# Start of the first layer's feed-forward up-projection: ordering and slot rotation of the formed weight blocks, the last token block's turn, and one copy's timing in the recurrence

A Trainium2 kernel in Tile, reviewed for correctness before it was run.

## The reference

~~~python
import jax, jax.numpy as jnp
from jax import lax
import numpy as np
D_MODEL = 1024
BATCH = 1
SEQ = 1024
DEPTH = 2
N_MIXERS = 2
N_A_LAYERS = (DEPTH + 1) // 2
N_B_LAYERS = DEPTH // 2
HGRN_EXPAND = 128
HGRN_HEADS = D_MODEL // HGRN_EXPAND
HGRN_HEAD_K = HGRN_EXPAND
HGRN_HEAD_V = D_MODEL // HGRN_HEADS
HGRN_CHUNK = 32
CONV_WIDTH = 31
D_FF = 4 * D_MODEL
DEEPNORM_ALPHA = (2.0 * DEPTH) ** 0.25
DEEPNORM_BETA = (8.0 * DEPTH) ** -0.25
LN_EPS = 1e-5
RMS_EPS = 1e-6
GATE_EPS = 1e-6
kernel_name = "hgrn2_conformer_interleaved_deepnorm"
def layer_norm(x, g, b):
    x32 = x.astype(jnp.float32)
    mu = jnp.mean(x32, axis=-1, keepdims=True)
    var = jnp.mean(jnp.square(x32 - mu), axis=-1, keepdims=True)
    y = (x32 - mu) * lax.rsqrt(var + LN_EPS) * g.astype(jnp.float32) + b.astype(jnp.float32)
    return y.astype(x.dtype)
def chunkwise_gated_recurrence(q, k, v, b):
    C = q.shape[-2]
    causal = jnp.tril(jnp.ones((C, C), dtype=bool))[:, :, None]
    def step(S, inp):
        qc, kc, vc, bc = inp
        diff = bc[..., :, None, :] - bc[..., None, :, :]
        decay = jnp.where(causal, jnp.exp(jnp.where(causal, diff, 0.0)), 0.0)
        scores = jnp.einsum('bhtd,bhsd,bhtsd->bhts', qc, kc, decay)
        o = (jnp.einsum('bhts,bhsv->bhtv', scores, vc)
             + jnp.einsum('bhtd,bhdv->bhtv', qc * jnp.exp(bc), S))
        b_last = bc[..., -1:, :]
        S = (jnp.exp(b_last)[..., 0, :, None] * S
             + jnp.einsum('bhsd,bhsv->bhdv', kc * jnp.exp(b_last - bc), vc))
        return S, o
    S0 = jnp.zeros(q.shape[1:3] + (q.shape[-1], v.shape[-1]), jnp.float32)
    _, o = lax.scan(step, S0, (q, k, v, b))
    return o
def hgrn2_mixer(h, w_in, lb, norm_g, w_out):
    B_, S_, D = h.shape
    H, dk, dv, C = HGRN_HEADS, HGRN_HEAD_K, HGRN_HEAD_V, HGRN_CHUNK
    nC = S_ // C
    proj = h @ w_in
    q, fz, v, g = jnp.split(proj, 4, axis=-1)
    q = jax.nn.silu(q.astype(jnp.float32))
    lb32 = lb.astype(jnp.float32)
    f = lb32 + (1.0 - lb32) * jax.nn.sigmoid(fz.astype(jnp.float32))
    log_f = jnp.log(jnp.maximum(f, GATE_EPS))
    k = 1.0 - f
    def to_chunks(t, d):
        return t.astype(jnp.float32).reshape(B_, nC, C, H, d).transpose(1, 0, 3, 2, 4)
    qc, kc, vc = to_chunks(q, dk), to_chunks(k, dk), to_chunks(v, dv)
    bc = jnp.cumsum(to_chunks(log_f, dk), axis=-2)
    o = chunkwise_gated_recurrence(qc, kc, vc, bc)
    o = o.transpose(1, 0, 3, 2, 4).reshape(B_, S_, H, dv)
    o = o * lax.rsqrt(jnp.mean(jnp.square(o), axis=-1, keepdims=True) + RMS_EPS)
    o = o * norm_g.astype(jnp.float32).reshape(H, dv)
    o = o.reshape(B_, S_, D) * jax.nn.silu(g.astype(jnp.float32))
    return o.astype(h.dtype) @ w_out
def conformer_conv_mixer(h, w_pw1, b_pw1, w_dw, b_dw, ln_g, ln_b, w_pw2, b_pw2):
    u = h @ w_pw1 + b_pw1
    a, gate = jnp.split(u, 2, axis=-1)
    u = a * jax.nn.sigmoid(gate)
    u = lax.conv_general_dilated(
        u, w_dw[:, None, :].astype(u.dtype), window_strides=(1,), padding=[(CONV_WIDTH - 1, 0)],
        dimension_numbers=('NWC', 'WIO', 'NWC'), feature_group_count=D_MODEL) + b_dw
    u = jax.nn.silu(layer_norm(u, ln_g, ln_b))
    return u @ w_pw2 + b_pw2
def setup_inputs(seed: int = 0) -> dict:
    key = jax.random.key(seed)
    ks = jax.random.split(key, 20)
    D, F, K = D_MODEL, D_FF, CONV_WIDTH
    beta = DEEPNORM_BETA
    def nrm(k, shape, scale):
        return jax.random.normal(k, shape, jnp.float32) * scale
    x = nrm(ks[0], (BATCH, SEQ, D), 1.0)
    ln_mix_g = 1.0 + nrm(ks[1], (DEPTH, D), 0.02)
    ln_mix_b = nrm(ks[2], (DEPTH, D), 0.02)
    ln_ffn_g = 1.0 + nrm(ks[3], (DEPTH, D), 0.02)
    ln_ffn_b = nrm(ks[4], (DEPTH, D), 0.02)
    ffn_w1 = nrm(ks[5], (DEPTH, D, F), D ** -0.5 * beta)
    ffn_w2 = nrm(ks[6], (DEPTH, F, D), F ** -0.5 * beta)
    col_scale = jnp.concatenate([jnp.ones((2 * D,), jnp.float32), jnp.full((D,), beta, jnp.float32),
                                 jnp.ones((D,), jnp.float32)])
    a_w_in = nrm(ks[7], (N_A_LAYERS, D, 4 * D), D ** -0.5) * col_scale
    a_lb_logits = nrm(ks[8], (N_A_LAYERS, D), 0.5)
    a_norm_g = 1.0 + nrm(ks[9], (N_A_LAYERS, D), 0.02)
    a_w_out = nrm(ks[10], (N_A_LAYERS, D, D), D ** -0.5 * beta)
    b_w_pw1 = nrm(ks[11], (N_B_LAYERS, D, 2 * D), D ** -0.5)
    b_b_pw1 = nrm(ks[12], (N_B_LAYERS, 2 * D), 0.02)
    b_w_dw = nrm(ks[13], (N_B_LAYERS, K, D), K ** -0.5)
    b_b_dw = nrm(ks[14], (N_B_LAYERS, D), 0.02)
    b_ln_g = 1.0 + nrm(ks[15], (N_B_LAYERS, D), 0.02)
    b_ln_b = nrm(ks[16], (N_B_LAYERS, D), 0.02)
    b_w_pw2 = nrm(ks[17], (N_B_LAYERS, D, D), D ** -0.5 * beta)
    b_b_pw2 = nrm(ks[18], (N_B_LAYERS, D), 0.02)
    return {"x": x, "ln_mix_g": ln_mix_g, "ln_mix_b": ln_mix_b, "ln_ffn_g": ln_ffn_g, "ln_ffn_b": ln_ffn_b,
            "ffn_w1": ffn_w1, "ffn_w2": ffn_w2,
            "a_w_in": a_w_in, "a_lb_logits": a_lb_logits, "a_norm_g": a_norm_g, "a_w_out": a_w_out,
            "b_w_pw1": b_w_pw1, "b_b_pw1": b_b_pw1, "b_w_dw": b_w_dw, "b_b_dw": b_b_dw,
            "b_ln_g": b_ln_g, "b_ln_b": b_ln_b, "b_w_pw2": b_w_pw2, "b_b_pw2": b_b_pw2}
def reference(x, ln_mix_g, ln_mix_b, ln_ffn_g, ln_ffn_b, ffn_w1, ffn_w2,
              a_w_in, a_lb_logits, a_norm_g, a_w_out,
              b_w_pw1, b_b_pw1, b_w_dw, b_b_dw, b_ln_g, b_ln_b, b_w_pw2, b_b_pw2):
    lb_soft = jax.nn.softmax(a_lb_logits.astype(jnp.float32), axis=0)
    lb_all = jnp.cumsum(lb_soft, axis=0) - lb_soft[0]
    for i in range(DEPTH):
        j = i // N_MIXERS
        if i % N_MIXERS == 0:
            mix = hgrn2_mixer(x, a_w_in[j], lb_all[j], a_norm_g[j], a_w_out[j])
        else:
            mix = conformer_conv_mixer(x, b_w_pw1[j], b_b_pw1[j], b_w_dw[j], b_b_dw[j],
                                       b_ln_g[j], b_ln_b[j], b_w_pw2[j], b_b_pw2[j])
        x = layer_norm(DEEPNORM_ALPHA * x + mix, ln_mix_g[i], ln_mix_b[i])
        ff = jnp.square(jax.nn.relu(x @ ffn_w1[i])) @ ffn_w2[i]
        x = layer_norm(DEEPNORM_ALPHA * x + ff, ln_ffn_g[i], ln_ffn_b[i])
    return x
_drawn_inputs = setup_inputs
def setup_inputs(seed=0):
    import zlib
    import numpy as np
    out = dict(_drawn_inputs(seed))
    spreads = {}
    factors = {'a_norm_g': 8.0,
     'b_b_pw1': 8.0,
     'b_b_dw': 7.133,
     'b_ln_g': 8.0,
     'b_ln_b': 8.0,
     'b_b_pw2': 4.16}
    for name, (base, spread) in spreads.items():
        noise = np.random.default_rng([zlib.crc32(name.encode()), seed]).standard_normal(out[name].shape)
        drawn = base * np.exp(spread * noise) if base else spread * noise
        out[name] = __import__('jax').numpy.asarray(drawn.astype(out[name].dtype))
    for name, factor in factors.items():
        out[name] = (out[name] * factor).astype(out[name].dtype)
    return out
~~~

## The kernel before

This version deadlocked:

~~~text
DeadlockException: Deadlock detected!
Tile dr_7201 (needed by I-7250, InstDMACopy from kernel.py::67) is waiting for a slot of tag 'ring_66_270' of pool 'space' (bufs=1); live tiles on the bytes of that tag's free slots: raw_5048.
Tile dr_7202 (needed by I-7253, InstDMACopy from kernel.py::67) is waiting for a slot of tag 'ring_66_271' of pool 'space' (bufs=1); live tiles on the bytes of that tag's free slots: raw_5049.
Tile dr_7199 (needed by I-7241, InstDMACopy from kernel.py::67) is waiting for a slot of tag 'ring_66_268' of pool 'space' (bufs=1); live tiles on the bytes of that tag's free slots: raw_5046.
Tile sum_5052 (needed by I-5071, InstTensorTensor from kernel.py::157) is waiting for a slot of tag 'ring_66_230' of pool 'space' (bufs=1); live tiles on the bytes of that tag's free slots: y_4471.
Tile dr_7200 (needed by I-7247, InstDMACopy from kernel.py::67) is waiting for a slot of tag 'ring_66_269' of pool 'space' (bufs=1); live tiles on the bytes of that tag's free slots: raw_5047.
Tile hr_5061 (needed by I-5208, InstActivation from kernel.py::1038) is waiting for a slot of tag 'ring_66_239' of pool 'space' (bufs=1); live tiles on the bytes of that tag's free slots: y_4471.
Tile hr_5062 (needed by I-5210, InstActivation from kernel.py::1038) is waiting for a slot of tag 'ring_66_240' of pool 'space' (bufs=1); live tiles on the bytes of that tag's free slots: xl_4787.
[cut]
~~~

Parts that the change does not touch are left out, as marked.

~~~python
from contextlib import ExitStack
from math import prod
import concourse.bass as bass
import concourse.tile as tile
from concourse import mybir
from concourse.masks import make_identity
F32 = mybir.dt.float32
F32R = mybir.dt.float32r
I32 = mybir.dt.int32
AF = mybir.ActivationFunctionType
ALU = mybir.AluOpType
PSUM = bass.MemoryType.PSUM
P = 128
D = 1024
S = 1024
KB = D // P
H = 8
HT = 512
NTB = HT // P
TAPS = 31
PAD = TAPS - 1
NFC = 8
NEAR = 2
ALPHA = 4.0 ** 0.25
LN_EPS = 1e-5
RMS_EPS = 1e-6
GATE_EPS = 1e-6
QSCALE = 2.0**-30
NRM, LB, BPW1, BDW, CLG, CLB, TAP = 0, 8, 16, 32, 40, 48, 56
NPAR = TAP + KB * TAPS
KBYTES = 220
PAIRS = [("q", 0), ("q", 1), ("q", 2), ("q", 3), ("g", 0), ("q", 4), ("q", 5), ("q", 6), ("g", 1), ("q", 7), ("g", 2), ("g", 3)]
NPOOL = (12, 11)
SEQ = "P00 P01 P02 P03 P04 P05 P06 P07 P10 P11 P12 P13 N0 P14 F0 P15 S0 P16 P17 UA0 UA1 E2 E3 N1 E4 F1 E5 E6 S1 E7 UB0 UB1 L2 L3 L4 L5 L6 L7"
ORDER = (1, 2, 6, 5, 7, 3, 4)
LATER = (6, 5, 3, 7, 4)
# ... lines 37 to 42 left out
class Slots:
    def __init__(self, nc, vector, slots, raws=None, spare=None, rate=0, when=()):
        self.nc, self.vector, self.slots, self.raws = nc, vector, slots, raws
        self.queue, self.todo, self.behind = [], [], []
        self.spare, self.rate, self.when, self.made = spare, rate, when, 0
    def plan(self, aps):
        self.todo.extend(aps)
    def split(self, slot, raw, c=slice(None)):
        self.nc.scalar.copy(out=slot[:, 0, c], in_=raw[:, c])
        self.vector.tensor_tensor(out=slot[:, 1, c], in0=raw[:, c], in1=slot[:, 0, c].bitcast(F32), op=ALU.subtract)
    def load(self, pieces=1):
        src, slot = self.todo.pop(0), self.slots()
        self.queue.append(slot)
        if isinstance(src, tuple):
# ... lines 57 to 59 left out
            return
        raw = self.raws() if self.raws else slot[:, 1].bitcast(F32)
        if self.behind:
            self.nc.gpsimd.tensor_copy(out=raw[:, :1], in_=self.behind.pop())
        step = 1024 // pieces
        for i in range(pieces):
            c = slice(i * step, (i + 1) * step)
            self.nc.sync.dma_start(out=raw[:, c], in_=src[:, c])
            self.split(slot, raw, c)
            yield
        self.count(slot)
    def count(self, slot):
        if self.spare:
            self.made += 1
            if self.made in self.when and self.made * self.rate // 8 > (self.made - 1) * self.rate // 8:
                self.spare(slot[:, 1, :1].bitcast(F32))
    def ahead(self, n):
        while self.todo and len(self.queue) < n:
            for _ in self.load():
                pass
    def take(self, n=1):
        self.ahead(n)
        got, self.queue = self.queue[:n], self.queue[n:]
        return got
class Forms(Slots):
    def __init__(self, nc, vector, slots, raws, sums, spare=None, rate=0, when=()):
        super().__init__(nc, vector, slots, raws, spare, rate, when)
        self.sums = sums
    def form(self, raw):
        slot = self.slots()
        self.split(slot, raw)
        self.queue.append(slot)
        self.count(slot)
    def add(self, x, y, out=None):
        out = self.sums() if out is None else out
        self.added = self.vector.tensor_tensor(out=out, in0=x, in1=y, op=ALU.add)
        return out
    def unit(self, aps, skip=0):
        a = []
        for ap in aps:
            a.append(self.raws())
            self.nc.sync.dma_start(out=a[-1], in_=ap)
        for x in a[skip:2]:
            self.form(x)
            yield
        s1 = self.add(a[2], a[3])
        s2 = self.add(s1, a[0])
        self.form(s2)
        yield
        self.form(s1)
        yield
        s2 = self.add(s2, a[1], s2)
        self.form(self.add(a[0], a[2], a[2]))
        yield
        self.form(s2)
        yield
        self.form(a[3])
        yield
    def ahead(self, n):
        while self.todo and len(self.queue) < n:
            units = self.todo[0]
            if isinstance(units[0], tuple):
                units = self.todo[0] = [self.unit(*u) for u in units]
            if all([next(u, units) is None for u in units]):
                continue
            self.todo.pop(0)
class LateForms(Forms):
    turned = True
    def unit(self, aps):
        a = []
        for ap in aps:
            a.append(self.raws())
            self.nc.sync.dma_start(out=a[-1], in_=ap)
        self.add(a[0], a[2], a[0])
# ... lines 134 to 158 left out
WAIT = object()
class Background:
# ... lines 161 to 163 left out
    def pump(self):
        now = self.pe[0] - self.margin
        while True:
            busy = False
            for jobs, clock in ((self.pooled, self.pool), (self.jobs, self.dve)):
# ... lines 169 to 198 left out
def body(ctx, tc, d, out):
    nc = tc.nc
    cst = ctx.enter_context(tc.tile_pool(name="cst", bufs=1))
    stat = ctx.enter_context(tc.tile_pool(name="stat", bufs=4))
    dram = ctx.enter_context(tc.tile_pool(name="dram", bufs=1, space=bass.MemoryType.DRAM))
    space = ctx.enter_context(tc.tile_pool(name="space", bufs=1)).ring(KBYTES * 1024)
    banks = ctx.enter_context(tc.tile_pool(name="ps", bufs=1, space=PSUM)).tile([P, 8, HT], F32, name="ps")
    edge = [0]
    def view(kb, shape, dt=F32, name="t"):
        at, top = int(kb * 1024), KBYTES * 1024
        if at < edge[0]:
            if edge[0] < top:
                space.tile([P, (top - edge[0]) // 4], F32, name="gap")
            edge[0] = 0
        if at > edge[0]:
            space.tile([P, (at - edge[0]) // 4], F32, name="gap")
        edge[0] = at + (prod(shape) + 7) // 8 * 32
        return space.tile([P, *shape], dt, name=name)
    def ring(kbs, shape, name, dt=F32):
        return Ring([view(kb, shape, dt, name) for kb in kbs])
    def run(kb, n, size):
        return [kb + i * size for i in range(n)]
    def slots(kbs, name):
        return ring(kbs, (2, 1024), name, F32R)
    def raws(kbs, name="raw"):
        return ring(kbs, (1024,), name)
    def bank(ids):
# ... lines 226 to 246 left out
    def aux():
        return rings["aux"]().rearrange("p (a b) -> p a b", a=NTB)
    def product(ps, parts, start=True):
        n = len(parts)
        for i, ((lh, ll), (rh, rl)) in enumerate(parts):
# ... lines 252 to 274 left out
    par = cst.tile([P, NPAR], F32, name="par")
    ident = cst.tile([P, P], F32, name="ident")
    wide_t, rows = (HT,), (NTB, P)
    XF, VS, VO = {}, {}, {}
    x00, x10, x01, x11, t6 = [view(kb, (4, HT), F32, "xr") for kb in run(112, 5, 8)]
    a0, a1, a2, a3, s5 = [view(kb, (2, 1024), F32, "vr") for kb in run(152, 5, 8)]
    vd = [[dram.tile([P, NTB, HT], F32, name=f"vd{m}{n}") for n in range(2)] for m in range(2)]
# ... lines 282 to 294 left out
    def block_sums(name, layer, c, after=None, gap=0, adds=None):
        t = sums[name, layer, c] = dram.tile([4, P, 1024], F32, name=f"sum_{name}{layer}{c}")
        v, w = t.rearrange("a p n -> p a n"), d[name][layer, c].rearrange("a p n -> p a n")
        queue = nc.sync if after is not None else nc.gpsimd
        if adds is not None:
            def copies(rows, after):
                nc.sync.dma_start(out=t[0:4:2, rows.start, 0:1], in_=after)
                queue.dma_start(out=v[rows, 0:2], in_=w[rows, 0:4:2])
# ... lines 303 to 319 left out
    def sum_set(of):
        name, layer, c = of
        t = sums[of] = dram.tile([4, P, 1024], F32, name=f"sum_{name}{layer}{c}")
        v, w = t.rearrange("a p n -> p a n"), d[name][layer, c].rearrange("a p n -> p a n")
        def copy(k):
            return lambda: nc.gpsimd.dma_start(out=v[:, 2 * k : 2 * k + 2], in_=w[:, 0 : 4 - 2 * k : 2 - k])
        def chained(i):
# ... lines 327 to 338 left out
    def sum_pieces(name, layer, c):
        t = sums[name, layer, c] = dram.tile([4, P, 1024], F32, name=f"sum_{name}{layer}{c}")
        v, w = t.rearrange("a p n -> p a n"), d[name][layer, c].rearrange("a p n -> p a n")
        def copy(i, q):
            def go(after):
                nc.sync.dma_start(out=t[i : i + 1, 0, 0:1], in_=after)
                nc.sync.dma_start(out=v[:, i], in_=w[:, q])
# ... lines 346 to 421 left out
    nhalf = cst.tile([P, 8], F32, name="nhalf")
    nc.gpsimd.memset(nhalf, -0.5)
    qs = cst.tile([P, 1], F32, name="qs")
# ... lines 425 to 456 left out
    sm = cst.tile([P, 4, H], F32, name="sm")
    lb, oml, nrm = cst.tile([P, H], F32, name="lb"), cst.tile([P, H], F32, name="oml"), cst.tile([P, H], F32, name="nrm")
    def bounds():
# ... lines 460 to 462 left out
        vector.tensor_tensor(out=sm[:, 3], in0=sm[:, 1], in1=sm[:, 2], op=ALU.mult)
        vector.tensor_tensor(out=lb, in0=sm[:, 3], in1=sm[:, 3], op=ALU.subtract)
        vector.tensor_scalar(out=oml, in0=lb, scalar1=-1.0, scalar2=1.0, op0=ALU.mult, op1=ALU.add)
        vector.tensor_scalar(out=nrm, in0=par[:, NRM : NRM + H], scalar1=1.0 / QSCALE, scalar2=None, op0=ALU.mult)
# ... lines 467 to 472 left out
    od = [[dram.tile([P, HT], F32, name=f"od{h}{n}") for n in range(2)] for h in range(H)]
    zd = [dram.tile([P, H, HT], F32, name=f"zd{n}") for n in range(2)]
    fs = ring((152, 156, 128, 132), (2, HT), "fs", F32R)
    free = [view(kb, wide_t, F32, "pr") for kb in run(112, 5, 2)]
    total = view(122, wide_t, F32, "total")
    made, blocks_of, at_block, at_form = [], {}, [0], [0]
# ... lines 479 to 484 left out
    def make_form(wait=1):
# ... lines 486 to 495 left out
        def low():
            vector.tensor_tensor(out=lo, in0=raw, in1=hi.bitcast(F32), op=ALU.subtract)
            if i == 2:
                plus(b[0], b[0], b[2])
# ... lines 500 to 506 left out
        def high():
            nc.scalar.copy(out=hi, in_=raw)
            later(wait, low)
        high()
# ... lines 511 to 513 left out
    def mul(o, a, b):
        vector.tensor_tensor(out=o, in0=a, in1=b, op=ALU.mult)
    def cutout(t, at, dims):
        return bass.AP(tensor=t.tensor, offset=t.offset + at, ap=[t.ap[0], *dims])
    def load_values(i, at=None):
# ... lines 519 to 521 left out
    def recurrence(h):
        B = qk[h]
        Q, K = B[:, 0], B[:, 1]
        n2 = 2 * HT
        F, T = p1("f"), p1("T")
# ... lines 527 to 534 left out
            mul(totals[2 * n], t[:, 0], t[:, 1])
        def scale(n):
            nb = n2 // (2 * n)
            o, step = cutout(Q, n, [[n2 - n, 2], [2 * n, nb], [1, n]]), 4 if n == 4 else 1
            mul(o, o, cutout(totals[n], 0, [[step, 2], [2 * step, nb], [0, n]]))
        def levels(i, a, b):
            for s in range(0, n2, 32):
                c, r = divmod(s, P)
                tensor.matmul(level_ps[r : r + 32, c, 32 * i : 32 * i + 32], a[:, s : s + 32], b[:, s : s + 32], start=True, stop=True)
        def put(i):
            near = mask[:, i : i + 1, :].to_broadcast([P, 2 * NTB, 32]).bitcast(I32)
            vector.copy_predicated(blocks, near, level_ps[:, :, 32 * i : 32 * i + 32])
        def lay(r):
            nc.scalar.copy(out=A[r : r + 32, :, r : r + 32], in_=blocks[r : r + 32])
        def far(r):
            nc.scalar.copy(out=A[r : r + 32, :, r + 32 :], in_=level_ps[r : r + 32, :, r + 32 :])
        vector.tensor_scalar(out=F, in0=K, scalar1=GATE_EPS, scalar2=None, op0=ALU.max)
        later(1, lambda: nc.scalar.activation(K, K, AF.Identity, bias=qs, scale=-QSCALE))
        yield
        pairs, kpairs, kfours = F.rearrange("p (b s) -> p b s", s=2), K.rearrange("p (b s) -> p b s", s=2), K.rearrange("p (b s) -> p b s", s=4)
        mul(kpairs[:, :, 0], kpairs[:, :, 0], pairs[:, :, 1])
        mul(pairs[:, :, 1], pairs[:, :, 1], pairs[:, :, 0])
        yield
        mul(kfours[:, :, :2], kfours[:, :, :2], fours[:, :, 3:].to_broadcast([P, 2 * P, 2]))
        mul(fours[:, :, 2:], fours[:, :, 2:], fours[:, :, 1:2].to_broadcast([P, 2 * P, 2]))
        mul(Q, Q, F)
        yield
        rt, kd = p1("rt"), p1("kd")
        other, mine = [[n2 - 4, 2], [8, P], [1, 4]], [[n2 + 4, 2], [8, P], [1, 4]]
        vector.reciprocal(rt, totals[4])
        nc.scalar.copy(out=cutout(kd, 4, other), in_=cutout(B, 4, other))
        yield
        mul(cutout(kd, 0, mine), cutout(B, 0, mine), cutout(rt, 0, [[1, 2], [2, P], [0, 4]]))
        scale(4)
        yield
        total(4)
        total(8)
        yield
        levels(1, K, Q)
        levels(0, kd[:, 1], kd[:, 0])
        total(16)
        later(1, lambda: (scale(8), put(1)))
        yield
        total(32)
        later(1, lambda: put(0))
        yield
        if h == H - 1:
            load_values(2 * h, F[:, :HT].rearrange("p (a b) -> p a b", a=NTB))
        levels(2, K, Q)
        total(64)
        later(1, lambda: (scale(16), put(2)))
        yield
        for n in (32, 64):
            for s in range(0, n2, 2 * n):
                c, r = divmod(s, P)
                for q in range(0, n, 32):
                    tensor.matmul(level_ps[r + q : r + q + 32, c, r + n : r + 2 * n], K[:, s + q : s + q + 32], Q[:, s + n : s + 2 * n], start=True, stop=True)
            if n == 32:
                later(1, lambda: scale(32))
                later(2, lambda: [lay(r) for r in range(0, P, 32)])
                yield
# ... lines 596 to 603 left out
        kt = p1("kt")
        later(1, lambda: [nc.scalar.copy(out=kt[:, c], in_=out_ps[:, c]) for c in (slice(NTB), slice(NTB, nk))])
        if h == H - 1:
            load_values(2 * h + 1, F[:, HT:].rearrange("p (a b) -> p a b", a=NTB))
# ... lines 608 to 610 left out
        def settle(half):
            ss = stat.tile([P, 2, 4], F32, tag="ss", name="ss")
# ... lines 613 to 641 left out
        def outer(cs):
            for c in cs:
                tensor.matmul(state_ps[:, c % NTB], kt[:, c, :], values(c), start=True, stop=True)
        def chain(cs):
            for c in cs:
# ... lines 647 to 652 left out
        def attend(cs):
            for c in cs:
                tensor.matmul(out_ps[:, c, :], A[:, c, :], values(c), start=True, stop=c == 0)
                if c:
                    tensor.matmul(out_ps[:, c, :], Q[:, c * P : (c + 1) * P], states[c], start=False, stop=True)
        outer(range(NTB))
        later(1, lambda: chain(range(NTB)))
# ... lines 660 to 675 left out
    LAG = 9
# ... lines 677 to 687 left out
    def evacuate(p, i, st, ps):
# ... lines 689 to 702 left out
        def gated_key(src, scale):
            K = qk[j][:, 1, part]
# ... lines 705 to 877 left out
    def split(hi, lo, ps, scale=None):
        if scale is None:
            nc.scalar.copy(out=hi, in_=ps)
            return vector.tensor_tensor(out=lo, in0=ps, in1=hi.bitcast(F32), op=ALU.subtract)
        else:
            nc.scalar.activation(hi, ps, AF.Copy, scale=scale)
            vector.scalar_tensor_tensor(out=lo, in0=ps, scalar=scale, in1=hi.bitcast(F32), op0=ALU.mult, op1=ALU.subtract)
    def vec(kb, name, layer):
        t = view(kb, (D,), F32, name)
# ... lines 887 to 892 left out
    def rstd_of(bs):
        mv = stat.tile([P, 5], F32, tag="mv", name="mv")
# ... lines 895 to 898 left out
    def moments(yt):
        bs = stat.tile([P, 2, 6], F32, tag="bs", name="bs")
# ... lines 901 to 904 left out
    def act_norm(yt, g, b, junk, behind=None):
        if behind is not None:
            nc.gpsimd.tensor_copy(out=junk[:, :1], in_=behind)
        m = stat.tile([P, 5], F32, tag="mv", name="mv")
        nc.scalar.activation(junk, yt, AF.Copy, accum_out=m[:, 0:1])
# ... lines 910 to 915 left out
    def norm(yt, g, b):
        mu, rs = moments(yt)
        vector.scalar_tensor_tensor(out=yt, in0=yt, scalar=mu, in1=g, op0=ALU.subtract, op1=ALU.mult)
        vector.scalar_tensor_tensor(out=yt, in0=yt, scalar=rs, in1=b, op0=ALU.mult, op1=ALU.add)
    def turn(yt, xt, t, k0, nk):
        for k in range(0, nk, 4):
            pt = aux()
            for j in range(4):
                tensor.transpose(pt[:, j, :], yt[:, (k0 + k + j) * P : (k0 + k + j + 1) * P], ident)
            split(xt[:, 0, k : k + 4, t * P : (t + 1) * P], xt[:, 1, k : k + 4, t * P : (t + 1) * P], pt)
    def keep(half, t, src):
        nc.sync.dma_start(out=kept[half][t], in_=src)
    bp2 = [None]
    kept = [dram.tile([NTB, P, D], F32, name=f"kept{h}") for h in range(2)]
    hf = [[{i: dram.tile([P, 1024], F32, name=f"hf{l}_{c}_{i}") for i in ORDER} for c in range(NFC)] for l in range(2)]
    ha = [dram.tile([P, 2048], F32, name=f"ha{c}") for c in range(NFC)]
    ready = {}
    ahead = [("wpw1", (j, i)) for j in range(KB) for i in (1, 0)] + [("wpw2", (n, k)) for n in range(2) for k in range(4)] + [("w1", (i,)) for i in range(4 * NEAR)] + [("w1q", (1, c, i)) for c in range(NEAR, NEAR + 3) for i in range(2)]
    def blocks(name, layer, c):
        return [d[name][layer, c, q] for q in range(4)]
    def forms_of(x, out, only=(5, 6, 7, 4)):
        t = {i: out(i) for i in only}
        if 5 in only:
            vector.tensor_tensor(out=t[5], in0=x[0][0], in1=x[0][1], op=ALU.subtract)
            vector.scalar_tensor_tensor(out=t[6], in0=t[5], scalar=-1.0, in1=x[1][1], op0=ALU.mult, op1=ALU.subtract)
        if 7 in only:
            vector.tensor_tensor(out=t[7], in0=x[1][1], in1=x[0][1], op=ALU.subtract)
        if 4 in only:
            vector.scalar_tensor_tensor(out=t[4], in0=t[6], scalar=-1.0, in1=x[1][0], op0=ALU.mult, op1=ALU.subtract)
        return t
    rings["mm"] = bank((0, 1, 2, 5, 6, 7))
    g, b = gain(192, "ln_mix", 0)
    y = [view(160 + 16 * h, (NTB, D), F32, "y") for h in range(2)][::-1]
    for half in range(2):
        for t in range(NTB):
            nc.sync.dma_start(out=y[half][:, t], in_=d["x"][half * HT + t * P : half * HT + (t + 1) * P])
    late_x = {4: view(212, (4, HT), F32, "x4")}
    early = [Slots(nc, vector, slots((204,), "fw"), raws((0,))), Slots(nc, vector, slots((112, 120), "fw"), raws((96, 100)))]
    early.append(Slots(nc, vector, slots((144,), "fw"), raws((152,))))
    xf = {i: view(kb, (2, 4, HT), F32R, f"x1f{i}") for i, kb in ((6, 0), (5, 16), (3, 32), (1, 64), (2, 80), (7, 96), (4, 128))}
    early[0].plan(blocks("w1q", 0, 0)[:1])
    early[1].plan([blocks("w1q", 0, 0)[1], blocks("w1q", 0, 1)[0]])
    early[2].plan(blocks("w1q", 0, 1)[1:2])
    temp, x01 = {}, {}
    def behind(late, early):
        tc.add_manual_dep(late.ins, early.ins.name, mybir.DependencyInfo(mybir.DependencyClass.NoSync, mybir.DependencyReason.DATA), reason="order")
    def of(x, t, i=slice(None)):
        return x[..., t * P : (t + 1) * P] if i == slice(None) else x[:, i, :, t * P : (t + 1) * P]
    def turned(yt, k0):
        pt = aux()
        for j in range(4):
            tensor.transpose(pt[:, j, :], yt[:, (k0 + j) * P : (k0 + j + 1) * P], ident)
        return pt
    def less(out, x, y):
        return vector.tensor_tensor(out=out, in0=x, in1=y, op=ALU.subtract)
    def minus_both(out, x, y):
        vector.scalar_tensor_tensor(out=out, in0=x, scalar=-1.0, in1=y, op0=ALU.mult, op1=ALU.subtract)
    def spot(t, k):
        if t < NTB - 1:
            return of(late_x[(7, 3)[k]], NTB - 1)
        return y[1][:, NTB - 2, k * HT : (k + 1) * HT].rearrange("p (a b) -> p a b", a=4)
    def x1_split(i, t, src):
        split(of(xf[i], t, 0), of(xf[i], t, 1), src)
    def x1_first(t):
        s, pt = spot(t, 0), turned(y[1][:, t, :], 0)
        turned_less = less(s, of(xf[1], t, 0).bitcast(F32), pt)
        if t == NTB - 1:
            behind(turned_less, fw.added)
        vector.tensor_tensor(out=s, in0=s, in1=of(xf[1], t, 1).bitcast(F32), op=ALU.add)
        x1_split(5, t, s)
        temp[t], x01[t] = s, pt
    def x1_second(t):
        s, pt = spot(t, 1), turned(y[1][:, t, :], 4)
        minus_both(s, temp[t], pt)
        nc.scalar.copy(out=of(late_x[3], t), in_=pt)
        less(of(late_x[7], t), of(late_x[3], t), x01[t])
        x1_split(6, t, s)
        x4 = of(late_x[4], t)
        minus_both(x4, s, of(xf[2], t, 0).bitcast(F32))
        less(x4, x4, of(xf[2], t, 1).bitcast(F32))
    def x1_late(i, k):
        nc.gpsimd.tensor_copy(out=xf[i][:, 0, k, :1], in_=fw.queue[0][:, 1, :1].bitcast(F32))
        split(xf[i][:, 0, k : k + 2], xf[i][:, 1, k : k + 2], late_x[i][:, k : k + 2])
    def x1_block(half, t):
        norm(y[half][:, t, :], g, b)
        keep(half, t, y[half][:, t, :])
        if half == 0:
            bg.chores += [lambda k=k: turn(y[0][:, t, :], xf[1 + k // 4], t, k, 4) for k in (0, 4)]
            return
        if t == 0:
            bg.done()
            late_x.update({i: view(kb, (4, HT), F32, "xl") for i, kb in ((7, 176), (3, 184))})
        if t < NTB - 1:
            bg.chores += [lambda: x1_first(t), lambda: x1_second(t)]
    for half in range(2):
        for t, n in early_out + ((0, 1), (1, 1), (3, 0), (2, 1), (3, 1)) if half == 0 else [(t, n) for t in range(NTB) for n in range(2)]:
            ps = acc()
            if half or (t, n) not in early_out:
# ... lines 1014 to 1016 left out
            if n == 1:
                if half == 1 and t == 0:
                    early[0].ahead(1)
                x1_block(half, t)
                if half == 0 and t:
                    bg.chore()
    for e in early[1:]:
        e.ahead(2)
    def store(layer, c, i, q, src):
        dst = hf[layer][c][i].rearrange("p (q h n) -> p q h n", q=2, h=2)
        nc.sync.dma_start(out=dst if q is None else dst[:, q], in_=src)
    class Up:
        def __init__(self):
            self.layer, self.xf, self.turned = 0, xf, None
            self.zs, self.ws = bank((0, 1, 2, 5)), bank((6, 7))
            self.c = ring(run(56, 4, 2), wide_t, "c")
            self.hr = ring(run(168, 2, 8), (2, 2, HT), "hr")
            self.t = ring(run(184, 4, 2), (2, 256), "ht")
            self.of = {}
        def put(self, hr, m, n, t, src, scale):
            nc.scalar.activation(t, src, AF.Relu, scale=scale)
            nc.scalar.activation(hr[:, m, n], t, AF.Square)
        def settle(self, c):
            for q in range(2):
                self.first(self.of[c], q)
        def first(self, u, q):
            u["h", q] = self.hr()
            self.put(u["h", q], 0, 0, u[1, q], u[1, q], 1.0)
        def form(self, c, i, f, copies=None, late=False):
            u = self.of.setdefault(c, {})
            opens, turned = (1, 2, 3 if c == self.turned else 5), c == self.turned
            for q in range(2):
                parts = [(two(f, slice((q * 4 + k) * P, (q * 4 + k + 1) * P)), two(self.xf[i], k)) for k in range(4)]
                if i == 1:
                    u["z", q] = self.zs()
# ... lines 1052 to 1055 left out
                if i in (1, 6, opens[2]):
                    t = u[i, q] = (copies or self.c)()
                    nc.scalar.copy(out=t, in_=ps)
                elif i == 4:
                    self.put(u["h", q], 1, 0, self.c(), ps, -1.0)
                elif turned and i == 5:
# ... lines 1062 to 1064 left out
                    u[5, q] = u[3, q]
                    vector.tensor_tensor(out=u[5, q], in0=ps, in1=u[5, q], op=ALU.subtract)
                else:
                    t = u[{2: 1, 7: 5, 3: 6}[i], q]
# ... lines 1069 to 1075 left out
            if i == 4:
                for q in range(2):
# ... lines 1078 to 1080 left out
                    for i, src in ((1, b[0][0]), (2, b[1][0]), (3, b[1][1]), *t.items()):
                        store(self.layer, c, i, q, src)
                del self.of[c]
    class LateUp(Up):
        def __init__(self, xs):
            self.layer, self.xf, self.turned = 1, xs, NEAR
            self.zs, self.ws = bank((1, 5, 2, 6)), bank((3, 7, 0, 4))
            self.c = ring((132, 134, 136, 138, 128, 130), wide_t, "c")
# ... lines 1089 to 1104 left out
    def soon(c, w, st, xs):
# ... lines 1106 to 1108 left out
        for i in (1, 2):
            (f,) = w.take(1)
            for q, ps in enumerate(pss):
# ... lines 1112 to 1114 left out
                else:
                    r = st["r"]()
                    nc.scalar.activation(r, ps, AF.Relu)
                    nc.scalar.activation(v[:, q, 1], r, AF.Square)
            w.ahead(3)
        nc.sync.dma_start(out=ha[c].rearrange("p (a n) -> p a n", n=256), in_=hr)
    def up_half(layer, c, half, w, st, xt, then=()):
# ... lines 1122 to 1125 left out
        for j in range(4):
            (w1,) = w.take(1)
            ps = acc()
            product(ps, narrow(w1, xt))
            w.ahead(3)
            r = st["r"]()
            nc.scalar.activation(r, ps, AF.Relu)
# ... lines 1133 to 1142 left out
        for i, src in ((1, b[0][0]), (2, b[1][0]), (3, b[1][1]), *t.items()):
            store(layer, c, i, None, src)
    def plan_down(layer, fw, fh):
        fw.plan([form("w2", layer, c, i) for i in ORDER for c in range(NFC)])
        fh.plan([hf[layer][c][i] for i in ORDER for c in range(NFC)])
    def down_all(y, fw, fh, after, then, first):
        z, w = [banks[:, gi] for gi in range(4)], [banks[:, 4 + gi] for gi in range(4)]
        place = {1: (0, 0, ALU.add), 2: (0, 0, ALU.add), 6: (0, 1, ALU.add), 5: (1, 1, ALU.subtract), 7: (1, 1, ALU.subtract)}
        place.update({3: (0, 1, ALU.add), 4: (1, 0, ALU.subtract)})
        def one(gi, i, f, h, start=False):
            half, tb = divmod(gi, 2)
# ... lines 1154 to 1165 left out
        for i in ORDER:
            for c in range(NFC if i != 4 else 2):
                f, h = fw.take(), fh.take()
                if (i, c) in first:
                    first[i, c](f[0][:, 1, :1].bitcast(F32))
                fw.ahead(4)
                fh.ahead(4)
                for gi in range(4):
                    one(gi, i, f, h, c == 0 and i in (1, 2, 5))
                    if c == NFC - 1:
                        into(gi, i)
            if i == 3:
                if then:
                    bp2[0] = vec(216, "b_pw2", 0)
                rings["aux"] = bank((4, 5))
                rows = [lambda gi=gi: after(gi // 2, 2 + gi % 2) for gi in range(4)]
                for _ in range(2 if then else 4):
                    rows.pop(0)()
        f, h = fw.take(NFC - 2), fh.take(NFC - 2)
        for gi in range(4):
            for c in range(0, NFC - 2, 2):
# ... lines 1187 to 1189 left out
                rings["aux"] = bank((0, 4))
            if gi == 1 and then:
                then()
            end = after(gi // 2, gi % 2)
            if gi == 1:
                while rows:
                    rows.pop(0)()
            if end:
                end()
    hold, staged = [], []
    def spare(after, late_cast=False):
        if not hold:
            return
        slot, raw = hold
        now = stat.tile([P, 2, 4], F32, tag="ss", name="ss")[:, 0, :1]
        nc.vector.tensor_copy(out=now, in_=after)
        if staged:
            key = staged.pop()
            if late_cast:
                nc.gpsimd.tensor_copy(out=slot[:, 0, :1], in_=now)
            nc.scalar.copy(out=slot[:, 0].bitcast(F32R), in_=raw)
            vector.tensor_tensor(out=slot[:, 1].bitcast(F32R), in0=raw, in1=slot[:, 0], op=ALU.subtract)
            ready[key] = tuple(dram.tile([P, 1024], F32, name=f"ready{len(ready)}_{i}") for i in range(2))
            for i in range(2):
                nc.sync.dma_start(out=ready[key][i], in_=slot[:, i])
        if ahead:
            name, at = ahead.pop(0)
            nc.gpsimd.tensor_copy(out=raw[:, :1], in_=now)
            nc.sync.dma_start(out=raw, in_=d[name][at])
            staged.append((name, at))
    fw = Forms(nc, vector, slots((112, 120, 48, 144, 152), "fw"), raws(run(192, 4, 4)), raws(run(160, 2, 4), "sum"), lambda after: spare(after, True), 3, range(44))
    fw.todo = [[(blocks("w1q", 0, c), 2 if c < 2 else 0)] for c in range(NFC)]
    up = Up()
    bg.chores += [lambda: None, lambda: x1_first(NTB - 1), lambda: x1_second(NTB - 1)] + [lambda: None] * 3
    bg.chores += [lambda i=i, k=k: x1_late(i, k) for i in (7, 3, 4) for k in (0, 2)]
    fw.ahead(1)
    up.form(0, 1, early[0].take(1)[0])
    up.form(0, 2, early[1].take(1)[0], late=True)
    up.form(1, 1, early[1].take(1)[0], ring((208, 210), wide_t, "c1"))
    up.form(1, 2, early[2].take(1)[0], late=True)
    up.settle(0)
    fw.ahead(3)
    up.ws = bank((6, 7, 3, 4))
    summing = []
    for c in range(NFC):
        for i in ORDER[2 if c < 2 else 0 :]:
            (f,) = fw.take(1)
            fw.ahead(3)
            if (c, i) == (0, 7):
                bg.done()
            up.form(c, i, f)
            if summing:
                summing.pop(0)(f[:1, 1, :1].bitcast(F32))
        if c in (0, 2):
            summing += sum_pieces(*to_sum.pop(0))
        if c == 0:
            up.settle(1)
            hold += [view(208, (2, 1024), F32, "spare"), view(216, (1024,), F32, "next")]
    y = [view(32 + 16 * h, (NTB, D), F32, "y") for h in range(2)]
    fw = Slots(nc, vector, slots([112, 120, 144, 152, 128, 136, 168], "dw"), raws([192, 196, 200, 204, 160, 164], "dr"), spare, 6, range(10, 50))
    fh = Slots(nc, vector, slots([0, 8, 16, 24, 96, 104, 176], "dh"))
    g, b = gain(184, "ln_ffn", 0)
    def residual(after, which):
        for half, t in which:
            nc.gpsimd.tensor_copy(out=y[half][:, t, :1], in_=after)
            nc.sync.dma_start(out=y[half][:, t, :], in_=kept[half][t])
    every = [(half, t) for half in range(2) for t in range(NTB)]
    xa, xb = half_x(64, "xa"), half_x(112, "xb")
    x2T, sT, x3T = [xa, xb], [xa, xb], [xa, None]
    def to_conv(half, t):
        def normed():
            if half == 0 and t % 2:
                norm(y[half][:, t, :], g, b)
            else:
                act_norm(y[half][:, t, :], g, b, (wa if half else fw).raws(), x2T[0][:, 1, KB - 1, 2 * P - 1 : 2 * P].bitcast(F32) if half else None)
            if half == 1 or t < 2:
                keep(half, t, y[half][:, t, :])
# ... lines 1267 to 1276 left out
        bg.chores.append(turned)
    wa = Slots(nc, vector, slots([192, 200, 208, 96, 104, 176], "wa"), raws(run(20, 3, 4)))
    steps = [(w[:-1], int(w[-1])) for w in SEQ.split()]
    def plan_conv():
        for op, i in steps:
# ... lines 1282 to 1287 left out
            elif op == "E":
                wa.plan([ready.get(("w1q", (1, i, j)), d["w1q"][1, i, j]) for j in range(2)])
        wa.ahead(2)
    plan_down(0, fw, fh)
    down_all(y, fw, fh, to_conv, plan_conv, {(1, 2): lambda after: residual(after, every)})
    assert not ahead and not staged
    nc.sync.dma_start(out=sm[:, :2], in_=d["lmix"])
    rings["mm"] = bank((1, 5, 2, 6))
    stA = {"hr": ring(run(0, 2, 8), (8, 256), "ha"), "r": ring(run(16, 2, 2), wide_t, "r")}
    big = Room(((144, 176), (216, 220)), {"u": ((PAD + HT,), 6), "r": (wide_t, 2), "cb": (wide_t, 4), "prod": (wide_t, 3), "z": (wide_t, 2), "halo": ((KB, PAD), 1)})
    cvs = bank((3, 7))
# ... lines 1299 to 1302 left out
    def pointwise(half, j):
# ... lines 1304 to 1306 left out
        product(pa, narrow(wA, x2T[half]))
        wa.ahead(3)
        if len(conv) >= 6:
            bg.flush(conv[-6])
# ... lines 1311 to 1315 left out
        else:
            nc.scalar.copy(out=u[:, :PAD], in_=halo[:, j, :])
        vector.scalar_tensor_tensor(out=u[:, PAD:], in0=pa, scalar=par[:, BPW1 + j : BPW1 + j + 1], in1=sg, op0=ALU.add, op1=ALU.mult)
        if half == 0:
            nc.scalar.copy(out=halo[:, j, :], in_=u[:, HT:])
        sums = {}
        pooled.append(convolve_pool(half, j, u, sums))
# ... lines 1323 to 1342 left out
    def convolve(half, j, u, sums, other):
# ... lines 1344 to 1359 left out
        def back():
# ... lines 1361 to 1365 left out
            if j % 4 == 3:
                if j == 3:
                    cs[half] = stat.tile([P, NTB, 2, 6], F32, tag="cs", name="cs", bufs=1)
# ... lines 1369 to 1371 left out
    def normalise(half):
# ... lines 1373 to 1376 left out
        mv = stat.tile([P, NTB, 5], F32, tag="mv4", name="mv", bufs=2)
# ... lines 1378 to 1414 left out
    def second(half):
# ... lines 1416 to 1439 left out
        for n, t in ((n, t) for n in range(2) for t in range(NTB)):
# ... lines 1441 to 1455 left out
            if n == 1:
# ... lines 1457 to 1462 left out
                off = stat.tile([P, 5], F32, tag="mv", name="mv")[:, 0:1]
# ... lines 1464 to 1467 left out
    def late_forms():
# ... lines 1469 to 1472 left out
        def part(t, i, k):
            return t[:, i, k : k + 2].bitcast(F32)
        def less(o, p, q):
            vector.tensor_tensor(out=o, in0=p, in1=q, op=ALU.subtract)
        def minus_both(o, p, t, k):
# ... lines 1478 to 1585 left out
    last = []
    def back(after, n):
        residual(after, every[2 * n : 2 * n + 2])
        if n == 1:
# ... lines 1590 to 1640 left out
def kernel(**inputs):
# ... lines 1642 to 1645 left out
    for name, a in _layout(inputs).items():
        arrays[f"in_{name}_dram"] = a
        aps[name] = nc.dram_tensor(f"in_{name}_dram", a.shape, mybir.dt.from_np(a.dtype), kind="ExternalInput").ap()
    out = nc.dram_tensor("out_0_dram", (S, D), F32, kind="ExternalOutput").ap()
# ... lines 1650 to 1654 left out
~~~

## The change

The first feed-forward layer mixes weight blocks prepared early with blocks formed on chip from sums of raw quadrants, while the last token block is still being normalised, turned and split. This version drops the explicit ordering edge between the last turn and the weight sums. It starts the formed-weight pipeline after the first three early products and rotates its five slots from 144 KB upward. In the recurrence, the copy of the unscaled query and key halves is deferred by one step so that ScalarE receives it later.

~~~diff
--- before.py
+++ after.py
@@ -91,9 +91,9 @@
         self.queue.append(slot)
         self.count(slot)
     def add(self, x, y, out=None):
         out = self.sums() if out is None else out
-        self.added = self.vector.tensor_tensor(out=out, in0=x, in1=y, op=ALU.add)
+        self.vector.tensor_tensor(out=out, in0=x, in1=y, op=ALU.add)
         return out
     def unit(self, aps, skip=0):
         a = []
         for ap in aps:
@@ -561,9 +561,9 @@
         yield
         rt, kd = p1("rt"), p1("kd")
         other, mine = [[n2 - 4, 2], [8, P], [1, 4]], [[n2 + 4, 2], [8, P], [1, 4]]
         vector.reciprocal(rt, totals[4])
-        nc.scalar.copy(out=cutout(kd, 4, other), in_=cutout(B, 4, other))
+        later(1, lambda: nc.scalar.copy(out=cutout(kd, 4, other), in_=cutout(B, 4, other)))
         yield
         mul(cutout(kd, 0, mine), cutout(B, 0, mine), cutout(rt, 0, [[1, 2], [2, P], [0, 4]]))
         scale(4)
         yield
@@ -966,9 +966,9 @@
         for j in range(4):
             tensor.transpose(pt[:, j, :], yt[:, (k0 + j) * P : (k0 + j + 1) * P], ident)
         return pt
     def less(out, x, y):
-        return vector.tensor_tensor(out=out, in0=x, in1=y, op=ALU.subtract)
+        vector.tensor_tensor(out=out, in0=x, in1=y, op=ALU.subtract)
     def minus_both(out, x, y):
         vector.scalar_tensor_tensor(out=out, in0=x, scalar=-1.0, in1=y, op0=ALU.mult, op1=ALU.subtract)
     def spot(t, k):
         if t < NTB - 1:
@@ -977,11 +977,9 @@
     def x1_split(i, t, src):
         split(of(xf[i], t, 0), of(xf[i], t, 1), src)
     def x1_first(t):
         s, pt = spot(t, 0), turned(y[1][:, t, :], 0)
-        turned_less = less(s, of(xf[1], t, 0).bitcast(F32), pt)
-        if t == NTB - 1:
-            behind(turned_less, fw.added)
+        less(s, of(xf[1], t, 0).bitcast(F32), pt)
         vector.tensor_tensor(out=s, in0=s, in1=of(xf[1], t, 1).bitcast(F32), op=ALU.add)
         x1_split(5, t, s)
         temp[t], x01[t] = s, pt
     def x1_second(t):
@@ -1216,17 +1214,17 @@
             name, at = ahead.pop(0)
             nc.gpsimd.tensor_copy(out=raw[:, :1], in_=now)
             nc.sync.dma_start(out=raw, in_=d[name][at])
             staged.append((name, at))
-    fw = Forms(nc, vector, slots((112, 120, 48, 144, 152), "fw"), raws(run(192, 4, 4)), raws(run(160, 2, 4), "sum"), lambda after: spare(after, True), 3, range(44))
+    fw = Forms(nc, vector, slots((144, 152, 48, 112, 120), "fw"), raws(run(192, 4, 4)), raws(run(160, 2, 4), "sum"), lambda after: spare(after, True), 3, range(44))
     fw.todo = [[(blocks("w1q", 0, c), 2 if c < 2 else 0)] for c in range(NFC)]
     up = Up()
     bg.chores += [lambda: None, lambda: x1_first(NTB - 1), lambda: x1_second(NTB - 1)] + [lambda: None] * 3
     bg.chores += [lambda i=i, k=k: x1_late(i, k) for i in (7, 3, 4) for k in (0, 2)]
-    fw.ahead(1)
     up.form(0, 1, early[0].take(1)[0])
     up.form(0, 2, early[1].take(1)[0], late=True)
     up.form(1, 1, early[1].take(1)[0], ring((208, 210), wide_t, "c1"))
+    fw.ahead(1)
     up.form(1, 2, early[2].take(1)[0], late=True)
     up.settle(0)
     fw.ahead(3)
     up.ws = bank((6, 7, 3, 4))
~~~

## The check

The check is the build for the chip, then a run in the instruction-level simulator with its race detector on. The run must end, and the outputs must be finite and agree with the reference within bounds. The ways it can end:

A. it passes
B. a data race: two accesses to the same memory (SBUF, PSUM or DRAM) that nothing orders, a PSUM bank conflict among them
C. a semaphore race: a wait that different increments can meet, or an increment or clear that is not ordered with a wait and can change what the wait sees
D. deadlock or hang: instructions wait on each other for ever, whether the build finds the cycle, the simulator stops, or the run times out
E. NaN or inf turns up in an output or on the way
F. wrong values: finite, but they differ from the reference by more than the check allows
G. a read of memory that was never written or still holds another tile's data, or an access out of bounds
H. the build refuses the kernel: no space, an operand or instruction that the hardware rules do not allow, or a check of the builder such as low-precision accumulation
I. the chip stops the program with an error

## The review, before the run

**What the old deadlock was.** `sum` sits at 160 and 164 KB, and `y[1]` covers 160–176 KB. The first `add` of `fw` needs the bytes of `y[1]`. `y[1]` cannot be released before `x1_first(3)` and `x1_second(3)`, because `spot(3, k)` lives in `y[1][:, 2]`. The edge `behind(turned_less, fw.added)` put `x1_first(3)` after that same add, which closes a cycle. The reported waiters `sum_5052` and `hr_5061` on `y_4471`, and `hr_5062` on `xl_4787`, all hang from it. The edge is now gone. `behind` stays defined, and no visible line reads `fw.added` or the return value of `less`.

**Sums against `y[1]`.** `fw.ahead(1)` now follows three forms. The last users of `y[1]` are the second and third chores, so if one chore runs per product they precede the sums in code order. No other edge from a sum back to `y[1]` is visible.

**Chore count (checked against the move).** `x1_late` reads `fw.queue[0]`, so the queue must be filled before the seventh chore. The list is one `None`, two turns, three `None`, then six late splits. Two products per form give six chores over three forms, so the first late split falls inside `up.form(1, 2, ...)`, just after `fw.ahead(1)`. The full twelve end before `(0, 7)`, where `bg.done()` stands. The pop itself is in omitted lines, and a faster rate would raise an index error at build.

**New slot order (least trusted).** The first formed block goes to 144, which `early[2]` holds until the matmuls of `up.form(1, 2, ...)`. That form comes later in code than the write into 144.
- These matmuls need `early[2]`'s data, `xf[2]`, banks 6 and 7, and the evacuations of `up.form(0, 2, ...)`. None of these depends on a block formed by `fw`.
- `x1_late(7, ...)` waits for slot 144, but `up.form(1, 2, ...)` does not read `xf[7]`.
- The second `hr`, at 176, waits for `late_x[7]`. That waits for slot 144, then for `early[2]`, and the chain ends there. It costs PE idle time but forms no cycle.
- Slot 152 follows `early[2]`'s raw tile, freed by its split. Slot 48 has no visible live occupant. Slots 112 and 120 are free after forms (0,2) and (1,1).

**Raws.** The tiles at 192 and 196 follow the gain vectors. The one at 204 follows the slot of `early[0]`, freed by `up.form(0, 1, ...)`, which now precedes the load. `c1` at 208–212 takes the other half of that slot. The later `dr` loads on 192–204 come after these in code. `dr` also uses 160 and 164 and its loads carry few dependencies. The old report shows the `dr` loads queued behind the live `raw` tiles.

**Unit generator.** With `skip=2`, the first yield comes after `form(s2)`, so `ahead(1)` returns with exactly one entry. Five slots still cover a queue of three plus the block in use.

**Deferred copy.** `cutout(B, 4, other)` names Q at positions 4–7 of each 8 and K at positions 0–3. `scale(4)` multiplies exactly these elements in the next step. The copy must see them unscaled, so `later(1, ...)` has to fire before that step's body.
- The first step defers the `Identity` activation of K by one, and the next body multiplies `kpairs`, which needs the activated K.
- `later(1, lambda: scale(32))` must likewise precede the n=64 matmuls in the next body.

So the order is copy, then scale. The writes to `kd` through `mine` and `other` are disjoint, and `kd` is complete before `levels(0, ...)`. The lambda's names are not rebound.

**Races, PSUM, numerics.** Every access goes through tiles, so Tile derives the waits. The bank assignment and arithmetic are unchanged, and each slot is fully written before a matmul reads it.

Chances: A 0.76, B 0.01, C 0.01, D 0.13, E 0.01, F 0.04, G 0.01, H 0.03, I 0.00.

Forecast: A

## The result

The version passed the check. It also gave the right result on a Trainium2 chip.

## Why

**The cycle in the old version.** In old code order, the waiter came first. `fw.ahead(1)` ran before the three early forms, and its unit's first add was `s1 = self.add(a[2], a[3])`, into the `sum` tile at 160 KB. The holder was `y[1]`, 16 KB from 160 KB, whose last accessors came later: `x1_first(NTB - 1)` and `x1_second(NTB - 1)`, run as chores. A tile is released only after all its accessors. The edge `behind(turned_less, fw.added)` tied the holder's accessor to the unit's second add, which reads `s1`.

The second sum, at 164 KB, lies in `y[1]` as well. So the adds waited for `y[1]`, `y[1]` for `x1_first(3)`, and `x1_first(3)` for the second add. The report agrees: `sum_5052` waits on `y_4471`. The four `dr` lines wait on `raw_5046` to `raw_5049`, which fits the four raw tiles of a unit that could not proceed. They look like a consequence.

**Why the sums now get their bytes.** With the edge gone, nothing visible makes an accessor of `y[1]` depend on a sum. `x1_first(3)` reads `xf[1]` and `y[1]`, uses an `aux()` bank and writes `xf[5]`; `x1_second(3)` also uses `xf[2]`, `xf[6]` and the `late_x` tiles. None of these is formed by `fw` at that point. Any value from a sum used in `spot(3, k)` or in its input would bring the cycle back.

**The formed slot at 144 KB.** The waiter is again earlier in code: `fw.ahead(1)` writes a block into 144. The holder is `early[2]`'s slot, whose last readers are the matmuls of the following `up.form(1, 2, ...)`. Those read `xf[2]`, and nothing formed by `fw`, so the slot comes free. A small slip would close it. If that form read an `xf[7]` written by an earlier-traced `x1_late(7, k)`, it would wait for that call, whose first line reads `fw.queue[0]`, the block that itself waits for the slot. That variant was not run.

**The chore queue.** `x1_late` indexes `fw.queue[0]`, so `fw.ahead(1)` has to be traced before the first such chore. At least six chores stand before it in `bg.chores`: those of the new list, and any left over from earlier. The build succeeded, so the queue was not empty when `x1_late` was traced. Moving `fw.ahead(1)` later could raise an index error at build; not run.

**The raw tile at 204 KB.** It overlaps `early[0]`'s slot (204–212), last read by `up.form(0, 1, ...)`. That form now stands before the load in code, so the load follows an ordinary release.

**The deferred copy.** `other` is offset 4, step `n2 - 4` over two, step 8 over 128, then four elements. `scale(4)` builds the same pattern from `n = 4` and `nb = 1024 / 8 = 128`. So the copy reads exactly what the next step multiplies. It must be traced before `scale(4)`; Tile then keeps the write behind the read. The existing `later(1, ...)` for the `Identity` activation relies on the same order, since the next body multiplies `kpairs`. If the copy fired after `scale(4)`, `kd` would hold scaled values: finite and wrong. The outputs agree with the reference, so it fires in time. `mine` covers the other halves, so the two writes into `kd` do not meet.

**What is not settled.** Four edits came together: the edge, the moved `fw.ahead(1)`, the slot order and the deferred copy. No run shows the edge removed alone, or the other edits with the edge kept. The rate at which chores run lies in omitted code, so whether `x1_first(3)` is traced before or after the sums is a count, not an observation. The report is cut, so further waiters may exist.

## On a chip

The simulator pass, with its race detector, covers the modelled order of accesses, but it does not show that a same-engine read after a write is safe on silicon; the Trainium skill page "VectorE: DVE Perf Modes" measured some such reads as stale where two consecutive instructions had no semaphore between them. Here Tile places those waits, and the run on a Trainium2 chip also gave the right result.

## The review in hindsight

The review forecast A, and the version passed. Two steps decided it. The first was naming the old cycle: the edge "put `x1_first(3)` after that same add, which closes a cycle", with `sum` on the bytes of `y[1]`. In detail the edge named the second add, which reads the first one's sum; the cycle is the same. The second was following the new slot at 144 to the end of its chain: "`up.form(1, 2, ...)` does not read `xf[7]`". That settles the one visible place where the change put a waiter ahead of its holder's last reader.

The copy was also settled properly, by matching `other` element for element with `scale(4)` and by reading the meaning of `later(1, ...)` from an existing use.

One step was weaker. The clause "if one chore runs per product they precede the sums in code order" rests on a rate in omitted lines. The review marked it as a condition, and the argument does not need it: without the edge, nothing visible makes an accessor of `y[1]` wait for a sum in either order.

Its 0.13 for deadlock was tied to no single route; the part it marked least trusted was the new slot order, and the run showed no deadlock.

## What to carry to other kernels

Before adding a manual ordering edge, list the bytes that the earlier instruction must first obtain and every accessor of the tile that holds them now. If the later instruction is one of those accessors, the edge closes a cycle, as it did here. When slots are rotated, follow each waiter that stands in code before its holder's last reader until the chain ends without coming back. When a copy is deferred in a Tile kernel, compare its access pattern with every later write to its source and check that it is still traced before those writes and before the readers of its result. Without Tile, those orders also need explicit waits.
